# A change to a kernel

A Trainium2 kernel in Tile. Each change is traced through the code before it is run; then its result is given, and at the end why.

## The inputs

From the reference program:

~~~python
D_MODEL = 1024
BATCH = 1
SEQ = 1024
DEPTH = 1
MEM_LEN = 256
RET_HEADS = 8
RET_DK = 64
RET_DV = 64
RET_CHUNK = 128
RET_WIDTH = RET_HEADS * RET_DV
RET_THETA_BASE = 10000.0
DIFF_HEADS = 4
DIFF_DQK = 64
DIFF_DV = 2 * DIFF_DQK
DIFF_WIDTH = DIFF_HEADS * DIFF_DV
Q_BLOCK = 128
MIX_WIDTH = RET_WIDTH + DIFF_WIDTH
RET_QK_COLS = RET_HEADS * RET_DK
DIFF_QK_COLS = DIFF_HEADS * 2 * DIFF_DQK
IN_SIZES = (RET_QK_COLS, RET_QK_COLS, RET_WIDTH, RET_WIDTH, DIFF_QK_COLS, DIFF_QK_COLS, DIFF_WIDTH)
IN_COLS = 2 * RET_QK_COLS + 2 * RET_WIDTH + 2 * DIFF_QK_COLS + DIFF_WIDTH
XATTN_HEADS = 4
XATTN_DH = D_MODEL // XATTN_HEADS
FFN_HIDDEN = -(-(8 * D_MODEL) // (3 * 256)) * 256
EPS = 1e-6
kernel_name = "hymba_retention_diffattn_memxattn_swiglu"
_drawn_inputs = setup_inputs
def setup_inputs(seed: int = 0) -> dict:
    key = jax.random.key(seed)
    ks = jax.random.split(key, 24)
    f32 = jnp.float32
    def w(k, shape, fan_in):
        return jax.random.normal(k, shape, f32) * (fan_in ** -0.5)
    def gain(k, shape):
        return 1.0 + 0.02 * jax.random.normal(k, shape, f32)
    L = DEPTH
    return {
        "x": jax.random.normal(ks[0], (BATCH, SEQ, D_MODEL), f32),
        "mem": jax.random.normal(ks[1], (BATCH, MEM_LEN, D_MODEL), f32),
        "norm_mix": gain(ks[2], (L, D_MODEL)),
        "w_in": w(ks[3], (L, D_MODEL, IN_COLS), D_MODEL),
        "diff_q_gain": gain(ks[4], (L, DIFF_DQK)),
        "diff_k_gain": gain(ks[5], (L, DIFF_DQK)),
        "diff_lambda": 0.1 * jax.random.normal(ks[6], (L, 4, DIFF_DQK), f32),
        "diff_subln": gain(ks[7], (L, DIFF_DV)),
        "group_scale": gain(ks[8], (L, MIX_WIDTH)),
        "w_out": w(ks[9], (L, MIX_WIDTH, D_MODEL), MIX_WIDTH),
        "norm_x": gain(ks[10], (L, D_MODEL)),
        "norm_mem": gain(ks[11], (L, D_MODEL)),
        "xq": w(ks[12], (L, D_MODEL, D_MODEL), D_MODEL),
        "xkv": w(ks[13], (L, D_MODEL, 2 * D_MODEL), D_MODEL),
        "xq_gain": gain(ks[14], (L, XATTN_DH)),
        "xk_gain": gain(ks[15], (L, XATTN_DH)),
        "xo": w(ks[16], (L, D_MODEL, D_MODEL), D_MODEL),
        "norm_ffn": gain(ks[17], (L, D_MODEL)),
        "w_gate": w(ks[18], (L, D_MODEL, FFN_HIDDEN), D_MODEL),
        "w_up": w(ks[19], (L, D_MODEL, FFN_HIDDEN), D_MODEL),
        "w_down": w(ks[20], (L, FFN_HIDDEN, D_MODEL), FFN_HIDDEN),
    }
def setup_inputs(seed=0):
    import zlib
    import numpy as np
    out = dict(_drawn_inputs(seed))
    spreads = {}
    factors = {'diff_q_gain': 6.183,
     'diff_k_gain': 5.316,
     'diff_subln': 5.216,
     'group_scale': 4.805,
     'norm_x': 8.0,
     'norm_mem': 8.0,
     'xq_gain': 8.0,
     'xk_gain': 8.0,
     'norm_ffn': 13.698}
    for name, (base, spread) in spreads.items():
        noise = np.random.default_rng([zlib.crc32(name.encode()), seed]).standard_normal(out[name].shape)
        drawn = base * np.exp(spread * noise) if base else spread * noise
        out[name] = __import__('jax').numpy.asarray(drawn.astype(out[name].dtype))
    for name, factor in factors.items():
        out[name] = (out[name] * factor).astype(out[name].dtype)
    return out
~~~

## The kernel

This version passes the check below. Parts that the changes do not touch are left out, as marked.

~~~python
from contextlib import ExitStack
import numpy as np
import concourse.bacc as bacc
import concourse.bass as bass
import concourse.tile as tile
from concourse import bass_utils, mybir
F32 = mybir.dt.float32
F32R = mybir.dt.float32r
I32 = mybir.dt.int32
AF = mybir.ActivationFunctionType
ALU = mybir.AluOpType
AX = mybir.AxisListType
P = 128
S = 1024
D = 1024
NT = 8
KB = 8
M = 256
HID = 2816
# ... lines 20 to 31 stand in the diff
    nc = tc.nc
    ve, sc, gp, sp = nc.vector, nc.scalar, nc.gpsimd, nc.sync
    class pe:
        @staticmethod
        def matmul(*args, **kw):
            return tc.keep_in_program_order(nc.tensor.matmul(*args, **kw))
        @staticmethod
        def transpose(*args, **kw):
            return tc.keep_in_program_order(nc.tensor.transpose(*args, **kw))
    cp = ctx.enter_context(tc.tile_pool(name="const", bufs=1))
    big = ctx.enter_context(tc.tile_pool(name="big", bufs=2))
    stp = ctx.enter_context(tc.tile_pool(name="stp", bufs=NST))
    up = ctx.enter_context(tc.tile_pool(name="up", bufs=NW))
    kvp = ctx.enter_context(tc.tile_pool(name="kvp", bufs=2))
    tp4 = ctx.enter_context(tc.tile_pool(name="tp4", bufs=NT4))
    sm = ctx.enter_context(tc.tile_pool(name="sm", bufs=2))
    drp = ctx.enter_context(tc.tile_pool(name="drp", bufs=1, space=bass.MemoryType.DRAM))
    ps_mm = ctx.enter_context(tc.tile_pool(name="ps_mm", bufs=2, space=bass.MemoryType.PSUM))
    ps_s = ctx.enter_context(tc.tile_pool(name="ps_s", bufs=2, space=bass.MemoryType.PSUM))
    ps_ms = ctx.enter_context(tc.tile_pool(name="ps_ms", bufs=2, space=bass.MemoryType.PSUM))
    def t4(name, dt=F32):
        return tp4.tile([P, 1024], dt, tag="t4", name=name)
    def kv8(name, dt=F32):
        return kvp.tile([P, 2, 1024], dt, tag="kv", name=name)
    def mm(name):
        return ps_mm.tile([P, 512], F32, tag="mm", name=name)
    def ms(name):
        return ps_ms.tile([P, 512], F32, tag="ms", name=name)
    def s2(name):
        return ps_s.tile([P, 1024], F32, tag="S", name=name)
    def small(n, tag, name):
        return sm.tile([P, n], F32, tag=tag, name=name)
    def bc(ap, n):
        return ap.unsqueeze(2).broadcast_to([ap.shape[0], ap.shape[1], n])
    def low(eng, dst, src, hi):
# ... lines 67 to 76 stand in the diff
                tc.keep_in_program_order(c)
        else:
# ... lines 79 to 90 stand in the diff
            pe.matmul(ps, l, r, start=i == 0, stop=i == n - 1)
    def rsqrt(ss, n, mean, name):
        xh = small(32, "rs_x", f"rx_{name}")[:, :n]
        y = small(32, "rs_y", f"ry_{name}")[:, :n]
        w = small(32, "rs_w", f"rw_{name}")[:, :n]
        ve.tensor_scalar(out=xh, in0=ss, scalar1=-0.5 * mean, scalar2=-0.5 * EPS, op0=ALU.mult, op1=ALU.add)
        ve.tensor_scalar(out=ss, in0=ss, scalar1=mean, scalar2=EPS, op0=ALU.mult, op1=ALU.add)
        ve.tensor_scalar(out=y.bitcast(I32), in0=ss.bitcast(I32), scalar1=1, scalar2=None,
                         op0=ALU.logical_shift_right)
        ve.tensor_scalar(out=y.bitcast(I32), in0=y.bitcast(I32), scalar1=-1, scalar2=MAGIC,
                         op0=ALU.mult, op1=ALU.add)
        for it in range(3):
# ... lines 103 to 107 left out
            dst = ss if it == 2 else y
            ve.scalar_tensor_tensor(out=dst, in0=w, scalar=1.5, in1=y, op0=ALU.add, op1=ALU.mult)
    def halves(name):
        return [big.tile([P, KB, 2, 512], F32R, tag="A", name=f"{name}{h}") for h in range(2)]
    def tok(hv, k, t):
        ap = hv[t // 4]
        o = (t % 4) * P
        return ap[:, k, 0, o:o + P], ap[:, k, 1, o:o + P]
    p1 = ExitStack()
# ... lines 117 to 123 stand in the diff
    def t4b(name):
# ... lines 125 to 135 stand in the diff
    xT = halves("xT")
# ... lines 137 to 143 stand in the diff
        st = stage(f"xs{q}_{j}")
        xst[q, j] = st.rearrange("p (k t) -> p k t", k=4)
        sp.dma_start(xst[q, j], a["xT"][:, 4 * j:4 * j + 4, 256 * q:256 * q + 256])
        if q:
            g = bc(gains[:, G_MIX + 4 * j:G_MIX + 4 * j + 4], 256)
            tc.keep_in_program_order(gp.tensor_tensor(out=xst[q, j], in0=xst[q, j], in1=g, op=ALU.mult))
    def load_x(t, stage):
        xnt[t] = stage(f"x_{t}")
        sp.dma_start(xnt[t], a["x"][t])
    def split_x(q, j):
        s3 = xst.pop((q, j))
        hv, o = xT[q // 2], 256 * (q % 2)
        if q:
            hi, lo = (hv[:, 4 * j:4 * j + 4, x, o:o + 256] for x in range(2))
            sc.copy(hi, s3)
            low(ve, lo, s3, hi)
            return
        for i in range(4):
            k = 4 * j + i
            g = gains[:, G_MIX + k:G_MIX + k + 1]
            sc.activation(hv[:, k, 0, o:o + 256], s3[:, i], AF.Copy, scale=g)
            ve.scalar_tensor_tensor(out=hv[:, k, 1, o:o + 256], in0=s3[:, i], scalar=g,
                                    in1=hv[:, k, 0, o:o + 256].bitcast(F32), op0=ALU.mult, op1=ALU.subtract)
    rstd = cp.tile([P, NT], F32, tag="rstd", name="rstd")
    rstd2 = cp.tile([P, NT], F32, tag="rstd2", name="rstd2")
    def token_norm(q):
        for t in (2 * q, 2 * q + 1):
            xt = xnt.pop(t)
            sc.activation(xt, xt, AF.Square, accum_out=rstd[:, t:t + 1])
        sl = rstd[:, 2 * q:2 * q + 2]
        with tc.high_priority():
            rsqrt(sl, 2, 1.0 / D, f"x{q}")
        ve.tensor_tensor(out=rstd2[:, 2 * q:2 * q + 2], in0=sl, in1=sl, op=ALU.mult)
# ... lines 177 to 182 left out
    ident = const(cp, "ident", (P, P))
# ... lines 184 to 199 left out
    ve.tensor_scalar(out=gx[:, 0:4], in0=gains[:, G_GS:G_GS + 4], scalar1=0.5, scalar2=None, op0=ALU.mult)
    ve.tensor_scalar(out=gx[:, 4:8], in0=gains[:, G_GS + 4:G_GS + 8], scalar1=gains[:, G_SUB:G_SUB + 1],
                     scalar2=0.8, op0=ALU.mult, op1=ALU.mult)
    ve.tensor_scalar(out=gx[:, 8:9], in0=gains[:, G_DK:G_DK + 1], scalar1=0.125, scalar2=None, op0=ALU.mult)
    ve.tensor_scalar(out=gx[:, 9:11], in0=gains[:, G_XK:G_XK + 2], scalar1=1.0 / 16, scalar2=None, op0=ALU.mult)
    ve.tensor_tensor(out=gx[:, 9:11], in0=gx[:, 9:11], in1=gains[:, G_XQ:G_XQ + 2], op=ALU.mult)
# ... lines 206 to 212 left out
    def to_mix(om, kb, gain):
        mx = []
        def half(h, last):
            pt = ms(f"mt_{kb}_{h}")
            for t in range(4):
                pe.transpose(pt[:, t * P:t * P + P], om[:, (4 * h + t) * P:(4 * h + t + 1) * P], ident)
            if last:
                sc.activation(mixT[h][:, kb, 0, :], pt, AF.Copy, scale=gain)
                ve.scalar_tensor_tensor(out=mixT[h][:, kb, 1, :], in0=pt, scalar=gain,
                                        in1=mixT[h][:, kb, 0, :].bitcast(F32), op0=ALU.mult, op1=ALU.subtract)
                return
            if h == 0:
                mx.append(t4(f"mx{kb}"))
            sc.activation(mx[0][:, 512 * h:512 * h + 512], pt, AF.Copy, scale=gain)
            if h == 1:
                sp.dma_start(mix_d[kb], mx[0])
        return [lambda last: half(0, last), lambda last: half(1, last)]
    log_g = np.log1p(-(2.0 ** (-5.0 - np.arange(8))))
    pend2, pend3 = [], []
    def cols(u, k, n, o=0, w=None):
        kk = 1024 // n
        b = n * (k % kk) + o
        w = n if w is None else w
        hi, lo = u[k // kk]
        return hi[:, b:b + w], lo[:, b:b + w]
    class Ret:
# ... lines 239 to 247 stand in the diff
            if i == 0:
                self.ps = mm(f"g_r{self.g}_{t}")
            g, ps = self.g, self.ps
            mm3(ps, [(tok(xT, k, t), cols(self.w, k, 512)) for k in (2 * i, 2 * i + 1)], start=i == 0, stop=i == 3)
            if i < 3:
                return
            A, B, qk, v = (h1(f"r{x}{g}_{t}") for x in "ABqv")
# ... lines 255 to 257 left out
            src = r32(ps[:, 0:256])
            cosb = tab[:, t, 0:1, :].broadcast_to([P, 8, 32])
            sinb = tab[:, t, 1:2, :].broadcast_to([P, 8, 32])
            A, B, dst = r32(A), r32(B), r32(qk)
            ve.tensor_tensor(out=A, in0=src, in1=cosb, op=ALU.mult)
            ve.tensor_tensor(out=B, in0=src, in1=sinb, op=ALU.mult)
            gp.tensor_tensor(out=dst[:, 0::2, :], in0=A[:, 0::2, :], in1=B[:, 1::2, :], op=ALU.subtract)
            gp.tensor_tensor(out=dst[:, 1::2, :], in0=A[:, 1::2, :], in1=B[:, 0::2, :], op=ALU.add)
            sc.activation(v, ps[:, 256:384], AF.Copy, scale=rstd[:, t:t + 1])
            sc.activation(self.rg[:, t * P:t * P + P], ps[:, 384:512], AF.Copy, scale=rstd[:, t:t + 1])
# ... lines 268 to 298 left out
        def m3(self, n):
# ... lines 300 to 308 left out
            if n < NT - 1:
                for h in range(2):
                    q = slice(64 * h, 64 * h + 64)
                    dst = Rs[n % 2][q, q]
                    kv = sk[q, 128 + 64 * h:192 + 64 * h]
# ... lines 314 to 340 left out
    class Diff:
        def __init__(self, g, w):
            self.g, self.w = g, w
            self.kT = kv8(f"dkT{g}", F32R)
            self.kv = kvp.tile([P, NT, 2 * P], F32, tag="kv", name=f"dkv{g}")
            self.o = t4b(f"do{g}")
            self.q, self.ks, self.ss = {}, {}, {}
        def qgemm(self, p, i):
# ... lines 349 to 353 left out
            hv, o = xT[p // 2], 256 * (p % 2)
# ... lines 355 to 370 left out
        def gemm(self, t, i):
            if t % 2 == 0:
# ... lines 373 to 375 left out
                k0, k1 = 4 * (i - 2), 4 * (i - 1)
            else:
                k0, k1 = 2 * i, 2 * i + 2
# ... lines 379 to 402 left out
        def e3(self, t):
            tp = ms(f"dkt{self.g}_{t}")
            pe.transpose(tp[:, 0:P], self.ks.pop(t), ident)
            dst = slice(P * t, P * t + P)
# ... lines 407 to 410 left out
        def m1(self, i):
            g = self.g
            qh, ql, _ = self.q[i // 2]
# ... lines 414 to 417 left out
            nmx, Z, rz, cf = (sm.tile([P, 2], F32, tag=x, bufs=3, name=f"{x}{nm}") for x in ("nmx", "Z", "rz", "cf"))
# ... lines 419 to 421 left out
            for x in range(len(prods) + 2):
                for m in range(2):
                    y = x - 2 * m
                    if 0 <= y < len(prods):
                        c0, j = prods[y]
# ... lines 427 to 429 left out
            for m in range(2):
# ... lines 431 to 434 left out
                pt = t4(f"p{nm}_{m}")
                sc.activation(pt[:, :n], s[:, :n], AF.Exp, bias=nmx[:, m:m + 1], scale=rq[:, m:m + 1],
                              accum_out=Z[:, m:m + 1])
# ... lines 438 to 446 left out
        def m2(self, i, p0):
            nm = f"{self.g}_{i}"
            self.aT = t4(f"aT{nm}")
            for b in range(0, i + 1, 4):
# ... lines 451 to 454 left out
                dst = self.aT[:, b * P:(b + nb) * P]
# ... lines 456 to 478 left out
    class Mem:
        def __init__(self):
            self.h, self.l = ([t4(f"memT{x}{i}", F32R) for i in range(2)] for x in "hl")
            for j in range(2):
                st = raw(f"memTs{j}")
                sp.dma_start(st, a["memT"][:, 4 * j:4 * j + 4, :].rearrange("p k t -> p (k t)"))
                for i in range(4):
                    k = 4 * j + i
                    gm = gains[:, G_MEM + k:G_MEM + k + 1]
                    sl = slice(256 * i, 256 * i + 256)
                    sc.activation(self.h[j][:, sl], st[:, sl], AF.Copy, scale=gm)
                    ve.scalar_tensor_tensor(out=self.l[j][:, sl], in0=st[:, sl], scalar=gm,
                                            in1=self.h[j][:, sl].bitcast(F32), op0=ALU.mult, op1=ALU.subtract)
            self.rm = cp.tile([P, 2], F32, tag="rm", name="rm")
            for t in range(2):
                mt = t4(f"mem{t}")
                sp.dma_start(mt, a["mem"][t])
                sc.activation(mt, mt, AF.Square, accum_out=self.rm[:, t:t + 1])
            rsqrt(self.rm, 2, 1.0 / D, "m")
            self.kn = kv8("kn")
            self.vx = kv8("vx")
            self.ssk = small(8, "ssk", "ssk")
# ... lines 501 to 507 stand in the diff
                self.load(c + 2)
            if h == 0:
                self.ps = mm(f"xkv_{c}_{t}")
            ps = self.ps
            b = lambda k: slice(256 * (k % 4) + t * P, 256 * (k % 4) + t * P + P)
            mm3(ps[:, 0:256], [((self.h[k // 4][:, b(k)], self.l[k // 4][:, b(k)]), cols(self.u[c], k, 256))
                               for k in range(4 * h, 4 * h + 4)], start=h == 0, stop=h == 1)
            if h == 0:
                return
            dst = (self.kn if c < 4 else self.vx)[:, t, 256 * (c % 4):256 * (c % 4) + 256]
            sc.activation(dst, ps[:, 0:256], AF.Copy, scale=self.rm[:, t:t + 1])
            if c < 4:
                sq = h1(f"ksq{c}_{t}")
                sc.activation(sq, dst, AF.Square, accum_out=self.ssk[:, 4 * t + c:4 * t + c + 1])
# ... lines 522 to 544 left out
    def gemm(n, parts=range(4)):
# ... lines 546 to 556 left out
    def load_mix(i):
# ... lines 558 to 560 left out
        st = raw(f"mixs{kb}")
        sp.dma_start(st, mix_d[kb])
        for h in range(2):
            sl = slice(512 * h, 512 * h + 512)
            sc.copy(mixT[h][:, kb, 0, :], st[:, sl])
            low(ve, mixT[h][:, kb, 1, :], st[:, sl], mixT[h][:, kb, 0, :])
    def run_fin(last=False):
# ... lines 568 to 591 left out
    tc.keep_in_program_order(ve.tensor_tensor(out=lp, in0=lamv[:, 0::2, :], in1=lamv[:, 1::2, :], op=ALU.mult))
    ve.tensor_reduce(out=lsum, in_=lp, axis=AX.X, op=ALU.add)
    sc.activation(lsum, lsum, AF.Exp)
    ve.tensor_tensor(out=neglam, in0=lsum[:, 1:2], in1=lsum[:, 0:1], op=ALU.subtract)
    ve.tensor_scalar(out=neglam, in0=neglam, scalar1=-0.2, scalar2=None, op0=ALU.add)
# ... lines 597 to 599 left out
    for n in range(64):
# ... lines 601 to 611 left out
        gemm(n + LEAD, (0,))
        call("e1", n + LEAD - (1 if n else 2))
        gemm(n + LEAD, (1,))
        if n == 0:
# ... lines 616 to 621 left out
            gp.tensor_tensor(out=tab.rearrange("p t a b -> p t (a b)"), in0=tab.rearrange("p t a b -> p t (a b)"),
# ... lines 623 to 625 left out
        gemm(n + LEAD, (2,))
        run_fin()
        gemm(n + LEAD, (3,))
        drain(pend3)
        call("e3", n + LEAD - 2)
    while len(fins) > 2:
        run_fin(True)
    for n in range(64 + LEAD, 72):
        gemm(n)
        if n > 65 + LEAD:
# ... lines 636 to 668 stand in the diff
        return g
    grow = gain_row("g_x")
    hT = [None, None]
    mend = []
    def put(dst, name, t):
# ... lines 674 to 693 stand in the diff
        uo = [unit(U_XO + 2 * h + i, f"xo{h}_{i}") for i in range(2)]
        vh = tp4.tile([P, 2, 2, 256], F32R, tag="t4", name=f"xv{h}")
        vsl = vx[:, :, 256 * h:256 * h + 256]
        sc.copy(vh[:, :, 0, :], vsl)
        low(gp, vh[:, :, 1, :], vsl, vh[:, :, 0, :])
        hd[h] = [uq, uo, vh, None]
    def head_k(h):
        kT = tp4.tile([P, 2, 2, 256], F32R, tag="t4", name=f"xkT{h}")
        tp = ms(f"xkt{h}")
        for i in range(2):
            for t in range(2):
                pe.transpose(tp[:, i * 256 + t * P:i * 256 + t * P + P],
                             kn[:, t, 256 * h + i * P:256 * h + i * P + P], ident)
        for i in range(2):
            gk = gx[:, 9 + i:10 + i]
            sc.activation(kT[:, i, 0, :], tp[:, i * 256:i * 256 + 256], AF.Copy, scale=gk)
            ve.scalar_tensor_tensor(out=kT[:, i, 1, :], in0=tp[:, i * 256:i * 256 + 256], scalar=gk,
                                    in1=kT[:, i, 0, :].bitcast(F32), op0=ALU.mult, op1=ALU.subtract)
        hd[h][3] = kT
    def two(ap):
        return ap.rearrange("p (i t) -> p i t", i=2)
    def part2(name, src):
        t = tp4.tile([P, 2, 2, 256], F32R, tag="t4", name=name)
        sc.copy(t[:, :, 0, :], src)
        low(ve, t[:, :, 1, :], src, t[:, :, 0, :])
        return t
    st = {}
    def xG(n):
# ... lines 722 to 725 left out
        hv, o = hT[p // 2], 256 * (p % 2)
        ps = s2(f"xq{n}")[:, 0:512]
# ... lines 728 to 730 left out
        sq = hfp.tile([P, 512], F32, tag="xsq", bufs=1, name=f"xsq{n}")
        qT = part2(f"xqT{n}", two(ps))
        sc.activation(sq, ps, AF.Square)
        ve.tensor_tensor(out=sq[:, 0:256], in0=sq[:, 0:256], in1=sq[:, 256:512], op=ALU.add)
        st[n] = [qT, sq]
# ... lines 736 to 743 left out
        st[n] = [qT, rq]
    def xS(n):
# ... lines 746 to 753 left out
        nmx, Z = small(2, "xnm", f"xm{n}"), small(2, "xZ", f"xZ{n}")
        ve.tensor_reduce(out=nmx, in_=two(s[:, 0:512]), axis=AX.X, op=ALU.max, negate=True)
        ve.tensor_tensor(out=nmx, in0=nmx, in1=rq, op=ALU.mult)
        pr = hfp.tile([P, 512], F32, tag="xp", bufs=1, name=f"xp{n}")
        for e in range(2):
            sc.activation(pr[:, 256 * e:256 * e + 256], s[:, 256 * e:256 * e + 256], AF.Exp,
                          bias=nmx[:, e:e + 1], scale=rq[:, e:e + 1], accum_out=Z[:, e:e + 1])
        ve.reciprocal(Z, Z)
        ve.tensor_tensor(out=two(pr), in0=two(pr), in1=bc(Z, 256), op=ALU.mult)
        st[n] = pr
    def xT_(n):
        pr = st[n]
        tp = ms(f"xpt{n}")
        for mt in range(2):
            for e in range(2):
                pe.transpose(tp[:, 256 * mt + e * P:256 * mt + e * P + P],
                             pr[:, 256 * e + mt * P:256 * e + mt * P + P], ident)
        st[n] = part2(f"xpT{n}", two(tp))
    def xO(n):
        pT, vh = st[n], hd[n // 4][2]
        ot = ms(f"xot{n}")
        for i in range(2):
            mm3(ot[:, 256 * i:256 * i + 256],
# ... lines 777 to 783 stand in the diff
            t = 2 * p + e
            ps = mm(f"xo{n}_{e}_{c}")
            mm3(ps, [((oT[:, i, 0, e * P:e * P + P], oT[:, i, 1, e * P:e * P + P]),
# ... lines 787 to 794 stand in the diff
    head_k(0)
    mend.pop(0)(mm)
    xR(0)
    for n in range(15):
        old = list(mend)
        mend.clear()
        xS(n)
        xG(n + 1)
        if n == 11:
            hd["g"] = gain_row("g_ffn")
        xT_(n)
# ... lines 806 to 878 stand in the diff
    inv = f(1.0) / (f(10000.0) ** np.linspace(0.0, 1.0, half, dtype=f))
    ang = np.arange(S, dtype=f)[:, None] * inv.astype(f)[None, :]
    tab = np.stack([np.cos(ang.astype(np.float64)), np.sin(ang.astype(np.float64))], axis=1)
    tab = tab.reshape(NT, P, 2, half).transpose(1, 0, 2, 3)
    log_g = np.log1p(-(2.0 ** (-5.0 - np.arange(8))))
    i = np.arange(P)
    xi = np.exp(log_g[:, None] * (i + 1.0))
    xi = np.repeat(xi.reshape(4, 2, 1, P), 64, axis=2).reshape(4, P, P).transpose(1, 0, 2)
    zeta = (np.exp(log_g[:, None] * (127.0 - i)) / 8).T
    msk = np.where(i[None, :, None] <= i[None, None, :], np.exp(-log_g[:, None, None] * (i[None, :, None] + 1.0)), 0.0) / 8
    msk = msk.reshape(4, 2, P, P).transpose(2, 0, 1, 3)
    causal = np.where(i[None, :] <= i[:, None], 0.0, -1e30)
    ones = np.stack([i < 64, i >= 64, i >= 0], axis=1)
    r = {"tab": tab, "xi": xi, "zeta": zeta, "msk": msk, "ident": np.eye(P), "causal": causal, "ones": ones}
    return {k: np.ascontiguousarray(v, dtype=f) for k, v in r.items()}
def layout(x, mem, norm_mix, w_in, diff_q_gain, diff_k_gain, diff_lambda, diff_subln, group_scale, w_out,
# ... lines 895 to 898 left out
    r["x"] = x.reshape(NT, P, D)
    r["xT"] = x.T.reshape(KB, P, S).transpose(1, 0, 2)
    r["mem"] = mem.reshape(2, P, D)
    r["memT"] = mem.T.reshape(KB, P, M).transpose(1, 0, 2)
    w = w_in[0]
    cut = lambda o, c, i: w[:, o + c * i:o + c * i + c]
    def units(m):
        n = m.shape[1]
        kk = 1024 // n
        return m.reshape(KB // kk, kk, P, n).transpose(0, 2, 1, 3).reshape(KB // kk, P, 1024)
    u = []
    for g in range(4):
        u.append(units(np.concatenate([cut(512 * s, 128, g) for s in range(4)], axis=1)))
    for g in range(4):
        u.append(units(cut(2048, 128, g)))
        u.append(units(np.concatenate([cut(2560, 128, g), cut(3072, 128, g)], axis=1)))
    for c in range(2):
        u.append(units(w_out[0][:, 512 * c:512 * c + 512]))
    for c in range(8):
        u.append(units(xkv[0][:, 256 * c:256 * c + 256]))
    for c in range(4):
        u.append(units(xq[0][:, 256 * c:256 * c + 256]))
    u.append(xo[0].reshape(KB, P, D))
    for j in range(NH):
        for m in (w_gate[0], w_up[0]):
            u.append(units(m[:, j * P:j * P + P]))
    u.append(w_down[0].reshape(NH, P, D))
    r["w"] = np.concatenate(u)
    assert r["w"].shape == (NU, P, 1024)
    col = lambda v: v.reshape(-1, P).T
    dup = lambda v: np.concatenate([v, v])[:, None]
    r["gains"] = np.concatenate([col(norm_mix[0]), col(norm_mem[0]), col(group_scale[0]), col(diff_subln[0]),
                                 dup(diff_q_gain[0]), dup(diff_k_gain[0]), col(xq_gain[0]), col(xk_gain[0])], axis=1)
    r["g_x"] = np.broadcast_to(norm_x[0], (P, D))
    r["g_ffn"] = np.broadcast_to(norm_ffn[0], (P, D))
# ... lines 934 to 940 stand in the diff
    with tile.TileContext(nc) as tc:
        with ExitStack() as ctx:
            body(ctx, tc, aps, out)
    return nc
def kernel(**inputs):
    arrays = layout(**{k: np.asarray(v) for k, v in inputs.items()})
    nc = build(arrays)
# ... lines 948 to 951 left out
    return r.results[0]["out_0_dram"].reshape(1, S, D)
~~~

## The check

Each version is built for the chip and then run in the instruction-level simulator with its race detector on. The run must end, and the outputs must be finite and agree with the reference within bounds. A version can fail by a data race, a semaphore race, a deadlock, NaN or inf, wrong values, a read of memory that it has not written, or a refusal by the build. The simulator fills memory that was never written with NaN and refuses most reads of bytes that still belong to an earlier tile. Tile gives a tile its slot at its first write; tiles of one tag take their slots in the order in which the code first writes them, while other ready work may be reordered; a deadlock over slots is found when the kernel is built.

## Change 1, to the kernel above

~~~diff
--- before.py
+++ after.py
@@ -20,12 +20,12 @@
 NH = HID // P
 EPS = 1e-6
 MAGIC = 0x5F3759DF
-FFN_CHUNKS = [4, 4, 4, 4, 4, 2]
+NP = NH // 2
 G_MIX, G_MEM, G_GS, G_SUB, G_DQ, G_DK, G_XQ, G_XK = 0, 8, 16, 24, 25, 26, 27, 29
 NG = 31
 U_RET, U_DIF, U_OUT, U_KV, U_XQ, U_XO, U_GU, U_DN = 0, 16, 28, 36, 52, 60, 68, 112
 NU = 134
-NW, NST, NT4, NH1, NH5, LEAD = 11, 3, 6, 12, 8, 4
+NW, NST, NT4, NH1, NH5, LEAD = 9, 3, 6, 12, 8, 4
 AT_R = (0, 2, 3, 5)
 AT_D = (0, 2, 3)
 def body(ctx, tc, a, out):
@@ -67,10 +67,15 @@
         eng.tensor_tensor(out=dst, in0=src, in1=hi.bitcast(F32), op=ALU.subtract)
     def raw(name):
         return stp.tile([P, 1024], F32, tag="st", name=name)
+    ntp_ = [None]
     def unit(i, name, eng=None, pool=None, heng=None, stage=raw, pin=False):
         st = stage(f"st_{name}")
         sp.dma_start(st, a["w"][i])
-        hi, lo = ((pool or up).tile([P, 1024], F32R, tag="w", name=f"u{x}_{name}") for x in "hl")
+        if pool is ntp_[0] and pool is not None:
+            t = pool.tile([P, 2, 1024], F32R, tag="nt", name=f"u_{name}")
+            hi, lo = t[:, 0], t[:, 1]
+        else:
+            hi, lo = ((pool or up).tile([P, 1024], F32R, tag="w", name=f"u{x}_{name}") for x in "hl")
         if heng is None:
             c = sc.copy(hi, st)
             if pin:
@@ -79,12 +84,12 @@
             heng.tensor_copy(hi, st)
         low(eng or gp, lo, st, hi)
         return hi, lo
-    def mm3(ps, pairs, start=True, stop=True):
+    def mm3(ps, pairs, start=True, stop=True, **kw):
         n = len(pairs)
         for i, ((lh, ll), (rh, rl)) in enumerate(pairs):
-            pe.matmul(ps, lh, rh, start=start and i == 0, stop=False)
-            pe.matmul(ps, lh, rl, start=False, stop=False)
-            pe.matmul(ps, ll, rh, start=False, stop=stop and i == n - 1)
+            pe.matmul(ps, lh, rh, start=start and i == 0, stop=False, **kw)
+            pe.matmul(ps, lh, rl, start=False, stop=False, **kw)
+            pe.matmul(ps, ll, rh, start=False, stop=stop and i == n - 1, **kw)
     def mmf(ps, pairs):
         n = len(pairs)
         for i, (l, r) in enumerate(pairs):
@@ -117,7 +122,7 @@
     c1 = p1.enter_context(tc.tile_pool(name="c1", bufs=1))
     h1p = p1.enter_context(tc.tile_pool(name="h1p", bufs=NH1))
     h5p = p1.enter_context(tc.tile_pool(name="h5p", bufs=NH5))
-    uqp = p1.enter_context(tc.tile_pool(name="uqp", bufs=2))
+    uqp = p1.enter_context(tc.tile_pool(name="uqp", bufs=4))
     t4p = p1.enter_context(tc.tile_pool(name="t4p", bufs=3))
     def h1(name, dt=F32):
         return h1p.tile([P, 256], dt, tag="h1", name=name)
@@ -125,11 +130,11 @@
         return t4p.tile([P, 1024], F32, tag="t4b", name=name)
     def h5(name):
         return h5p.tile([P, P], F32, tag="h5", name=name)
-    def const(pool, name, shape, eng=gp):
+    def const(pool, name, shape, eng=sc):
         t = pool.tile(list(shape), F32, tag=name, name=name)
         eng.dma_start(t, a[name])
         return t
-    gains = const(cp, "gains", (P, NG), eng=sc)
+    gains = const(cp, "gains", (P, NG))
     lam_t = c1.tile([P, 384], F32, tag="lam", name="lam_t")
     lamv = lam_t[:, 0:256].rearrange("p (a d) -> p a d", a=4)
     sc.dma_start(lamv, a["lamv"])
@@ -137,7 +142,7 @@
     order = [("d", 0), ("r", 0), ("d", 1), ("r", 1), ("d", 2), ("r", 2), ("d", 3), ("r", 3)]
     def load_part(kind, g, i):
         if kind == "r":
-            return unit(U_RET + 4 * g + i, f"r{g}_{i}", eng=gp, pin=True)
+            return unit(U_RET + 4 * g + i, f"r{g}_{i}", eng=gp, pool=up if i else uqp, pin=True)
         return unit(U_DIF + 3 * g + i, f"d{g}_{i}", pool=uqp if i == 0 else up, pin=True)
     xst, xnt = {}, {}
     def load_xT(q, j, stage):
@@ -239,9 +244,9 @@
         def __init__(self, g, w):
             self.g, self.w = g, w
             self.msk = c1.tile([P, 2, P], F32, tag="msk", bufs=2, name=f"msk{g}")
-            gp.dma_start(self.msk, a["msk"][:, g])
+            sp.dma_start(self.msk, a["msk"][:, g])
             self.xi = c1.tile([P, P], F32, tag="xi", bufs=2, name=f"xi{g}")
-            gp.dma_start(self.xi, a["xi"][:, g])
+            sp.dma_start(self.xi, a["xi"][:, g])
             self.o, self.rg = t4b(f"ro{g}"), t4b(f"rg{g}")
             self.st = {}
         def gemm(self, t, i):
@@ -501,7 +506,7 @@
             self.u = {}
         def load(self, c):
             if c < 8:
-                self.u[c] = [unit(U_KV + 2 * c + i, f"kv{c}_{i}", eng=ve if i else gp, pin=c < 1) for i in range(2)]
+                self.u[c] = [unit(U_KV + 2 * c + i, f"kv{c}_{i}", eng=ve if i else gp, pool=up if i else uqp, pin=c < 1) for i in range(2)]
         def gemm(self, c, i):
             t, h = divmod(i, 2)
             if i == 0:
@@ -636,33 +641,36 @@
             run_fin(True)
     kn, vx = mem.kn, mem.vx
     p1.close()
-    bp = ctx.enter_context(tc.tile_pool(name="bp", bufs=1))
-    xr = bp.tile([P, NT, D], F32, tag="B", name="xr")
-    xnp = ctx.enter_context(tc.tile_pool(name="xnp", bufs=2))
-    hfp = ctx.enter_context(tc.tile_pool(name="hfp", bufs=2))
+    p2 = ExitStack()
+    bp = p2.enter_context(tc.tile_pool(name="bp", bufs=1))
+    xr2 = [bp.tile([P, 2, D], F32, tag="B", bufs=4, name=f"xr{t}") for t in range(4)]
+    xr = [xr2[t // 2][:, t % 2] for t in range(NT)]
+    xnp = p2.enter_context(tc.tile_pool(name="xnp", bufs=2))
+    hfp = p2.enter_context(tc.tile_pool(name="hfp", bufs=2))
+    ntp = ntp_[0] = p2.enter_context(tc.tile_pool(name="ntp", bufs=2))
     def add_res(t, c, ps):
-        sl = xr[:, t, 512 * c:512 * c + 512]
+        sl = xr[t][:, 512 * c:512 * c + 512]
         ve.tensor_tensor(out=sl, in0=ps, in1=sl, op=ALU.add)
     def xnp_tile(name):
         return xnp.tile([P, 1024], F32, tag="xn", name=name)
-    def normed(dst, t, grow, name, pool=None):
+    def normed(t, grow, name, pool=None):
         r = small(1, "rn", f"r_{name}")
         xn = (pool or xnp_tile)(f"xn_{name}")
-        sc.activation(xn, xr[:, t, :], AF.Square, accum_out=r)
+        sc.activation(xn, xr[t], AF.Square, accum_out=r)
         rsqrt(r, 1, 1.0 / D, name)
-        ve.scalar_tensor_tensor(out=xn, in0=xr[:, t, :], scalar=r, in1=grow, op0=ALU.mult, op1=ALU.mult)
-        def fin(pool=None):
-            hv, o = dst[t // 4], (t % 4) * P
-            n = KB if pool is None else KB // 2
-            for k0 in range(0, KB, n):
-                pt = (pool or s2)(f"tr_{name}_{k0}")
-                for k in range(n):
-                    pe.transpose(pt[:, k * P:k * P + P], xn[:, (k0 + k) * P:(k0 + k + 1) * P], ident)
-                p3 = pt.rearrange("p (k t) -> p k t", t=P)
-                ks = slice(k0, k0 + n)
-                sc.copy(hv[:, ks, 0, o:o + P], p3)
-                low(ve, hv[:, ks, 1, o:o + P], p3, hv[:, ks, 0, o:o + P])
-        return fin
+        ve.scalar_tensor_tensor(out=xn, in0=xr[t], scalar=r, in1=grow, op0=ALU.mult, op1=ALU.mult)
+        return xn
+    def to_hT(t, xn, pool=None):
+        n = KB if pool is None else KB // 2
+        hv, o = hT[t // 4], (t % 4) * P
+        for k0 in range(0, KB, n):
+            pt = (pool or s2)(f"tr_x{t}_{k0}")
+            for k in range(n):
+                pe.transpose(pt[:, k * P:k * P + P], xn[:, (k0 + k) * P:(k0 + k + 1) * P], ident)
+            p3 = pt.rearrange("p (k t) -> p k t", t=P)
+            ks = slice(k0, k0 + n)
+            sc.copy(hv[:, ks, 0, o:o + P], p3)
+            low(ve, hv[:, ks, 1, o:o + P], p3, hv[:, ks, 0, o:o + P])
     def gain_row(name):
         g = t4(name)
         sp.dma_start(g, a[name])
@@ -674,20 +682,50 @@
         if t % 4 == 0:
             dst[t // 4] = big.tile([P, KB, 2, 512], F32R, tag="A", name=f"{name}{t // 4}")
     for c in range(2):
-        u = [unit(U_OUT + 4 * c + i, f"wo{c}_{i}", eng=ve if i % 2 else gp) for i in range(4)]
+        u = [unit(U_OUT + 4 * c + i, f"wo{c}_{i}", eng=ve if i % 2 else gp, pool=ntp if c and i < 2 else None)
+             for i in range(4)]
         for t in range(NT):
             ps = mm(f"wo_{c}_{t}")
             mm3(ps, [(tok(mixT, k, t), cols(u, k, 512)) for k in kord])
             xt = t4(f"xres_{c}_{t}")[:, 0:512]
             sp.dma_start(xt, a["x"][t][:, 512 * c:512 * c + 512])
-            ve.tensor_tensor(out=xr[:, t, 512 * c:512 * c + 512], in0=ps, in1=xt, op=ALU.add)
+            ve.tensor_tensor(out=xr[t][:, 512 * c:512 * c + 512], in0=ps, in1=xt, op=ALU.add)
             if c == 0:
                 continue
             put(hT, "hT", t)
-            mend.append(normed(hT, t, grow, f"x{t}", pool=t4 if t % 2 else None))
+            xn = normed(t, grow, f"x{t}", pool=t4 if t % 2 else None)
+            mend.append(lambda pool=None, t=t, xn=xn: to_hT(t, xn, pool))
             if t in (3, 4, 5, 6):
                 mend.pop(0)(ms)
-    h3 = [None, None]
+    xns, bsrc, bt = [], {}, {}
+    def b_sums(p):
+        ev, od = xns
+        xns.clear()
+        eng = gp if p < 3 else ve
+        T1, T2, T4 = (hfp.tile([P, 512], F32, tag=f"bs{i}", bufs=1, name=f"bs{p}_{i}") for i in (1, 2, 4))
+        T3 = od[:, 0:512]
+        for dst, l, r in ((T1, od[:, 0:512], ev[:, 0:512]), (T2, od[:, 512:1024], T1), (T4, ev[:, 512:1024], T2),
+                          (T3, od[:, 512:1024], od[:, 0:512])):
+            eng.tensor_tensor(out=dst, in0=l, in1=r, op=ALU.subtract)
+        bsrc[p] = {1: ev[:, 0:512], 2: ev[:, 512:1024], 3: od[:, 512:1024], 5: T1, 6: T2, 7: T3, 4: T4}
+    def b_tiles(f):
+        if f in (1, 2, 3, 7):
+            if "B" not in bt:
+                bt["B"] = [big.tile([P, 4, 4, 512], F32R, tag="A", name=f"B{x}") for x in "lh"]
+            return [t[:, (1, 2, 3, 7).index(f)] for t in bt["B"]]
+        if f not in bt:
+            pool, tag, n = {5: (kvp, "kv", None), 6: (ntp, "nt", None), 4: (bp, "B", 4)}[f]
+            bt[f] = [pool.tile([P, 4, 512], F32R, tag=tag, bufs=n, name=f"B{f}{x}") for x in "lh"]
+        return bt[f]
+    def b_part(p, f, pool, eng=None):
+        pt = pool(f"bt{p}_{f}")
+        for k in range(4):
+            pe.transpose(pt[:, k * P:k * P + P], bsrc[p][f][:, k * P:k * P + P], ident)
+        p3 = pt.rearrange("p (k t) -> p k t", t=P)
+        lo, hi = (x[:, :, P * p:P * p + P] for x in b_tiles(f))
+        sc.copy(hi, p3)
+        low(ve, lo, p3, hi)
+    res_d = [drp.tile([P, D], F32, tag=f"res{t}", name=f"res_d{t}") for t in range(NT)]
     hd = {}
     def head(h):
         uq = [unit(U_XQ + 2 * h + i, f"xq{h}_{i}") for i in range(2)]
@@ -777,7 +815,7 @@
                 [((vh[:, mt, 0, i * P:i * P + P], vh[:, mt, 1, i * P:i * P + P]), (pT[:, mt, 0, :], pT[:, mt, 1, :]))
                  for mt in range(2)])
         st[n] = part2(f"xoT{n}", two(ot))
-    def xX(n, parts=range(4)):
+    def xX(n, parts=range(4), mm=mm):
         h, p = divmod(n, 4)
         oT, uo = st[n], hd[h][1]
         for e, c in [divmod(i, 2) for i in parts]:
@@ -787,8 +825,10 @@
                       cols(uo[i:i + 1], 0, 1024, 512 * c, 512)) for i in range(2)])
             add_res(t, c, ps)
             if h == 3 and c == 1:
-                put(h3, "h3T", t)
-                mend.append(normed(h3, t, hd["g"], f"f{t}"))
+                sp.dma_start(res_d[t], xr[t])
+                xns.append(normed(t, hd["g"], f"f{t}"))
+                if e:
+                    b_sums(p)
     mend.pop(0)(mm)
     xG(0)
     mend.pop(0)(mm)
@@ -806,73 +846,212 @@
         if n == 0:
             old[0](mm)
         else:
-            for i in range(2):
-                if old:
-                    old[i]()
-                xX(n - 1, (2 * i,))
-                if i:
+            for i in range(4):
+                if i == 3:
                     xR(n + 1)
-                xX(n - 1, (2 * i + 1,))
+                xX(n - 1, (i,))
+                if n == 14:
+                    b_part(0, (1, 2, 3)[i] if i < 3 else 7, ms)
         if n % 4 == 3:
             head_k(n // 4 + 1)
         xO(n)
         if n == 0:
             xR(n + 1)
     xS(15)
+    b_part(0, 5, ms)
     xX(14, (0, 1))
-    mend.pop(0)()
+    b_part(0, 6, mm)
+    b_part(0, 4, ms)
     xX(14, (2, 3))
+    for i, f in enumerate((1, 2, 3)):
+        b_part(1, f, (mm, ms)[i % 2])
     xT_(15)
-    mend.pop(0)()
-    j0 = 0
-    for ci, cn in enumerate(FFN_CHUNKS):
-        gts, ugs = [None] * cn, {}
-        def gate_up(jj, h, mid={}):
-            j = j0 + jj
-            if h == 0:
-                ugs[jj] = [unit(U_GU + 2 * j + i, f"gu{j}_{i}") for i in range(2)]
-                if jj < 2:
-                    kvt = kv8(f"gT{j}", F32R)
-                    gts[jj] = (kvt[:, 0], kvt[:, 1])
-                else:
-                    gts[jj] = (t4(f"gTh{j}", F32R), t4(f"gTl{j}", F32R))
-            ug, gt = ugs[jj], gts[jj]
-            ps = s2(f"gu{j}_{h}")
+    for i, f in enumerate((5, 6, 7, 4)):
+        b_part(1, f, (mm, ms)[i % 2])
+    def add(eng, dst, x, y):
+        eng.tensor_tensor(out=dst, in0=x, in1=y, op=ALU.add)
+    def sub(eng, dst, x, y):
+        eng.tensor_tensor(out=dst, in0=x, in1=y, op=ALU.subtract)
+    class Forms:
+        def __init__(self, j):
+            self.j, self.fs = j, {}
+            self.g, self.u = (raw(f"gu{j}_{i}") for i in range(2))
+            sp.dma_start(self.g, a["w"][U_GU + 2 * j])
+            sp.dma_start(self.u, a["w"][U_GU + 2 * j + 1])
+            self.form(1, self.g[:, 0:512], gp)
+            self.form(2, self.g[:, 512:1024], gp)
+        def form(self, f, src, eng):
+            self.fs[f] = t = up.tile([P, 2, 512], F32R, tag="w", name=f"f{f}_{self.j}")
+            sc.copy(t[:, 0], src)
+            low(eng, t[:, 1], src, t[:, 0])
+        def sums(self):
+            j, g, u = self.j, self.g, self.u
+            A11, A12, A21, A22 = g[:, 0:512], g[:, 512:1024], u[:, 0:512], u[:, 512:1024]
+            sa, sb = t4(f"sa{j}"), t4(f"sb{j}")
+            S1, S2, S4, S3 = sa[:, 0:512], sa[:, 512:1024], sb[:, 0:512], sb[:, 512:1024]
+            add(ve, S1, A21, A22)
+            self.form(5, S1, gp)
+            sub(ve, S2, S1, A11)
+            self.form(6, S2, ve)
+            sub(ve, S4, A12, S2)
+            self.form(3, S4, gp)
+            sub(ve, S3, A11, A21)
+            self.form(7, S3, ve)
+            self.form(4, A22, gp)
+    wT = {}
+    def w_forms(p):
+        r1, r2 = (raw(f"wd{p}_{i}") for i in range(2))
+        for i, r in enumerate((r1, r2)):
+            sp.dma_start(r, a["w"][U_DN + 2 * p + i])
+        x, y = t4(f"wTa{p}"), t4(f"wTb{p}")
+        B11, B12, B21, B22 = r1[:, 0:512], r1[:, 512:1024], r2[:, 0:512], r2[:, 512:1024]
+        sub(ve, x[:, 0:512], B12, B11)
+        sub(ve, x[:, 512:1024], B22, x[:, 0:512])
+        sub(ve, y[:, 0:512], B22, B12)
+        sub(ve, y[:, 512:1024], B21, x[:, 512:1024])
+        d = drp.tile([2, P, 1024], F32, tag=f"wT{p}", name=f"wT_d{p}")
+        sp.dma_start(d[0], x)
+        sp.dma_start(d[1], y)
+        wT[p] = d
+    gF, Gs = {}, {}
+    def g_forms(p):
+        g1, g2 = Gs.pop(2 * p), Gs.pop(2 * p + 1)
+        A11, A21, A12, A22 = g1[:, 0:512], g1[:, 512:1024], g2[:, 0:512], g2[:, 512:1024]
+        x, y = xnp_tile(f"gSa{p}"), xnp_tile(f"gSb{p}")
+        d = drp.tile([4, P, 1024], F32, tag=f"gF{p}", name=f"gF_d{p}")
+        sp.dma_start(d[0][:, 0:512], A11)
+        sp.dma_start(d[1], g2)
+        add(ve, x[:, 0:512], A21, A22)
+        sub(ve, x[:, 512:1024], x[:, 0:512], A11)
+        sub(ve, y[:, 0:512], A11, A21)
+        sub(ve, y[:, 512:1024], A12, x[:, 512:1024])
+        sp.dma_start(d[2], x)
+        sp.dma_start(d[3], y)
+        gF[p] = d
+    class GU:
+        def __init__(self, j):
+            self.j, self.forms = j, Forms(j)
+            self.fs = self.forms.fs
+            self.xz, self.y = s2(f"xz{j}"), mm(f"y{j}")
+            self.G = self.U = None
+        def prod(self, f, c=slice(0, 512)):
+            z = f in (3, 5)
+            ps = self.y[:, c] if f == 2 else self.xz[:, 512 * z + c.start:512 * z + c.stop]
+            A, (bl, bh) = self.fs[f], b_tiles(f)
+            mm3(ps, [((A[:, 0, P * kk:P * kk + P], A[:, 1, P * kk:P * kk + P]), (bh[:, kk, c], bl[:, kk, c]))
+                     for kk in range(4)], start=f in (1, 2, 5), skip_group_check=f not in (1, 2, 5))
+        def after(self, f, c=slice(0, 512)):
+            X, Z = self.xz[:, c], self.xz[:, 512 + c.start:512 + c.stop]
+            if self.G is None and f == 2:
+                self.G = t4(f"G{self.j}")
+            if self.U is None and f == 5:
+                self.U = hfp.tile([P, 512], F32, tag="xsq" if self.j % 2 else "xp", bufs=1, name=f"U{self.j}")
+            if f == 1 or f in (6,) or (f != 5 and self.G is None):
+                return
+            if f == 5:
+                sc.copy(self.U[:, c], Z)
+                return
+            G1, G2 = self.G[:, c], self.G[:, 512 + c.start:512 + c.stop]
+            U = self.U[:, c] if self.U is not None else None
+            if f == 2:
+                sc.copy(G1, self.y[:, c])
+                add(ve, G1, X, G1)
+                sc.activation(G1, G1, AF.Silu)
+            if f == 3:
+                sc.copy(G2, Z)
+                add(ve, G2, X, G2)
+                sc.activation(G2, G2, AF.Silu)
+            if f == 7:
+                add(ve, U, X, U)
+                gp.tensor_tensor(out=G2, in0=G2, in1=U, op=ALU.mult)
+            if f == 4:
+                ve.tensor_tensor(out=G1, in0=X, in1=G1, op=ALU.mult)
+                Gs[self.j] = self.G
+                if self.j % 2 and c.stop == 512:
+                    g_forms(self.j // 2)
+        def go(self, f, c=slice(0, 512)):
+            self.prod(f, c)
+            self.after(f, c)
+    c0, c1, call_ = slice(0, 256), slice(256, 512), slice(0, 512)
+    o = GU(0)
+    o.go(1, c0)
+    xO(15)
+    o.go(2, c0)
+    for i, f in enumerate((1, 2, 3, 5)):
+        b_part(2, f, (mm, ms)[i % 2])
+    xX(15, (0, 1), ms)
+    for i, f in enumerate((6, 7, 4)):
+        b_part(2, f, (mm, ms)[i % 2])
+    xX(15, (2, 3), ms)
+    o.forms.sums()
+    o.go(5, c0)
+    o.prod(6, c0)
+    o.go(3, c0)
+    for i, f in enumerate((1, 2)):
+        b_part(3, f, (mm, ms)[i % 2])
+    o.go(7, c0)
+    for i, f in enumerate((3, 5, 6, 7, 4)):
+        if i == 2:
+            o.go(4, c0)
+        b_part(3, f, (ms, mm)[i % 2])
+    for f in (1, 2, 5):
+        o.go(f, c1)
+    o.prod(6, c1)
+    o.go(3, c1)
+    for j in range(NH):
+        n = GU(j + 1) if j + 1 < NH else None
+        if n:
+            n.forms.sums()
+            n.go(1)
+        o.go(7, c1 if j == 0 else call_)
+        if n:
+            n.go(2)
+        o.go(4, c1 if j == 0 else call_)
+        if j % 2 == 0:
+            w_forms(j // 2)
+        if n:
+            n.go(5)
+            n.prod(6)
+            n.go(3)
+        o = n
+    res = [bp.tile([P, 2, D], F32, tag="B", bufs=4, name=f"res{t}") for t in range(4)]
+    res = [res[t // 2][:, t % 2] for t in range(NT)]
+    for t in range(NT):
+        sp.dma_start(res[t], res_d[t])
+    xs_ = [s2(f"dx{i}") for i in range(2)]
+    X = [xs_[i // 2][:, 512 * (i % 2):512 * (i % 2) + 512] for i in range(4)]
+    Y = [(mm, ms)[i // 2](f"dy{i}") for i in range(4)]
+    gsrc = {1: (0, 0), 2: (1, 0), 4: (1, 1), 5: (2, 0), 6: (2, 1), 7: (3, 0), 3: (3, 1)}
+    wsrc = {5: (0, 0), 6: (0, 1), 7: (1, 0), 4: (1, 1)}
+    outs = {1: [(X, 0, 0)], 2: [(Y, 0, 0, 1)], 6: [(X, 0, 1)], 5: [(Y, 1, 1)], 7: [(X, 1, 1, 1)],
+            3: [(Y, 0, 1, 1)], 4: [(X, 1, 0, 1)]}
+    h5_ = lambda i: slice(512 * i, 512 * i + 512)
+    for f in (1, 2, 6, 5, 7, 3, 4):
+        bank = Y if f in (2, 5, 3) else X
+        for p in range(NP):
+            s_ = raw(f"ds{f}_{p}")
+            d, x = gsrc[f]
+            sp.dma_start(s_[:, 0:512], gF[p][d][:, h5_(x)])
+            if f in wsrc:
+                d, x = wsrc[f]
+                sp.dma_start(s_[:, 512:1024], wT[p][d][:, h5_(x)])
+            else:
+                sp.dma_start(s_[:, 512:1024], a["w"][U_DN + 2 * p + (f > 1)][:, h5_(f == 3)])
+            hi, lo = (up.tile([P, 1024], F32R, tag="w", name=f"d{x}{f}_{p}") for x in "hl")
+            sc.copy(hi, s_)
+            low(ve, lo, s_, hi)
             for i in range(4):
-                if i in mid:
-                    mid[i]()
-                ks = range(4 * (i % 2), 4 * (i % 2) + 4)
-                mm3(ps[:, 512 * (i // 2):512 * (i // 2) + 512],
-                    [(cols(ug[i // 2:i // 2 + 1], k, P), (h3[h][:, k, 0, :], h3[h][:, k, 1, :])) for k in ks],
-                    start=i % 2 == 0, stop=i % 2 == 1)
-            sl = t4(f"sl{j}_{h}")[:, 0:512]
-            hs = slice(512 * h, 512 * h + 512)
-            sc.activation(sl, ps[:, 0:512], AF.Silu)
-            ve.tensor_tensor(out=sl, in0=ps[:, 512:1024], in1=sl, op=ALU.mult)
-            sc.copy(gt[0][:, hs], sl)
-            low(gp, gt[1][:, hs], sl, gt[0][:, hs])
-        if ci == 0:
-            gate_up(0, 0, {2: lambda: xO(15)})
-            for i in range(2):
-                mend.pop(0)(mm)
-                xX(15, (2 * i, 2 * i + 1))
-            gate_up(1, 0, {2: lambda: mend.pop(0)(mm), 3: lambda: mend.pop(0)(mm)})
-            gate_up(0, 1)
-            gate_up(1, 1)
-        for jj in range(0 if ci else 2, cn):
-            gate_up(jj, 0)
-            gate_up(jj, 1)
-        wd = [unit(U_DN + j0 + i, f"dn{j0 + i}") for i in range(cn)]
-        for t in range(NT):
-            for c in range(2):
-                ps = mm(f"dn{ci}_{t}_{c}")
-                mm3(ps, [((gts[i][0][:, t * P:t * P + P], gts[i][1][:, t * P:t * P + P]),
-                          cols(wd[i:i + 1], 0, 1024, 512 * c, 512))
-                         for i in range(cn)])
-                add_res(t, c, ps)
-                if ci == len(FFN_CHUNKS) - 1:
-                    sp.dma_start(out[t][:, 512 * c:512 * c + 512], xr[:, t, 512 * c:512 * c + 512])
-        j0 += cn
+                sl = slice(P * i, P * i + P)
+                mm3(bank[i], [((hi[:, sl], lo[:, sl]), (hi[:, 512:1024], lo[:, 512:1024]))],
+                    start=p == 0 and f in (1, 2, 5), stop=p == NP - 1, skip_group_check=f not in (1, 2, 5))
+        for b_, e, c, *last in outs[f]:
+            for i in range(4):
+                t = 2 * i + e
+                dst = res[t][:, h5_(c)]
+                add(ve, dst, b_[i], dst)
+                if last:
+                    sp.dma_start(out[t][:, h5_(c)], dst)
+    p2.close()
 def consts():
     f = np.float32
     half = 32
@@ -934,7 +1113,7 @@
     r["lamv"] = np.broadcast_to(diff_lambda[0][None], (P, 4, 64))
     return {k: np.ascontiguousarray(v) for k, v in r.items()}
 def build(arrays):
-    nc = bacc.Bacc("TRN2", target_bir_lowering=False, num_devices=1)
+    nc = bacc.Bacc("TRN2", target_bir_lowering=False, num_devices=1, dynamic_dma_scratch_size=1024)
     aps = {k: nc.dram_tensor(f"in_{k}_dram", v.shape, mybir.dt.from_np(v.dtype), kind="ExternalInput").ap()
            for k, v in arrays.items()}
     out = nc.dram_tensor("out_0_dram", (NT, P, D), F32, kind="ExternalOutput").ap()
~~~

### Trace

1. Hunks in order.
 - Constants: `FFN_CHUNKS` goes, `NP = 11` comes, NW 11→9.
 - `unit`: a branch for pool `ntp`, one tile [P,2,1024], tag "nt".
 - `mm3` forwards keywords.
 - `uqp` 2→4 slots. Ret unit 0 and each kv unit 0 move into it.
 - `const`, `msk` and `xi` DMAs move off gp.
 - `xr` becomes four [P,2,D] tiles, tag "B". `normed` returns xn, and `to_hT` splits off.
 - wo c=1, units 0 and 1, go to `ntp`.
 - `b_sums`, `b_tiles`, `b_part` and `res_d` are new.
 - The FFN becomes Forms/GU/w_forms/g_forms plus a seven-product down projection.
 - `build`: scratch 1024.

2. Space. Old phase two, in KiB: big 64, stp 12, up 44, kvp 16, tp4 24, xr 32, xnp 8, xsq and xp 4 = 204. It passed under about 208 (the Trainium skill's SBUF page: 224 active less 16 of descriptor scratch), so const, sm and unseen tags take under 4 KiB. New: 64+12+36+16+24+32+8, hfp 2+2+3·2=10, ntp 16 = 218 KiB = 223,232 bytes. Adding under 4,096 gives under 227,328. The limit with 1,024 of scratch is about 229,376−1,024, roughly 228,000. It fits. Phase one gains 8 in uqp and loses 8 in up. PSUM keeps 2+4+2 banks.

3. Does the small scratch starve a gp DMA? Every printed gp `dma_start` has moved to sc or sp. The left-out lines 177–212 cannot be examined.

4. Phase-one slots. Formerly up held d 4 + r 8 = 12 against 11, so the last lo waited for the previous group. Now it is d 4 + r 6 = 10 against 9: again only the last lo waits. uqp holds two unit-0 pairs, so d1 needs d0's pair and r1 needs r0's. kv: `load(c+2)` at `gemm(c,0)` waits for c's pair, and PE has c and c+1 already. Closed.

5. wo and heads with nine slots. wo c=0 takes 8, and c=1 takes 4 in up and both nt slots, with `hi, lo = t[:, 0], t[:, 1]` sliceable by `cols`. At a head change uo(h) 4 + uq(h+1) 4 = 8. uq is written before uo, and xX(4h+3) then frees uo(h). No cycle.

6. mend count: 8 appended, 4 popped at t=3..6, 3 before the loop, and the last by `old[0](mm)` at n=0. Later trips have nothing to pop, and the old pops are gone.

7. B algebra. With ev = even token tile and od = odd: T1=B12−B11, T2=B22−T1, T4=B21−T2, T3=B22−B12. T3 overwrites od[:,0:512] only after T1 read it, and its own read is elementwise in place. A side: `units` with n=128 lays out eight k blocks, so g[:,0:512] is gate k 0–3, A11; g's second half is A12; u gives A21 and A22. S1=A21+A22, S2=S1−A11, S4=A12−S2, S3=A11−A21, stored under 5, 6, 3, 7. Winograd's pairs match, with T4's sign turned so that product 4 is added.

8. GU accumulation. X takes 1, 6, 7, 4; Z takes 5, 3; y takes 2. G1=silu(P1+P2), read from X before 6 adds. U=P5. G2=silu(P1+P6+P5+P3). After 7, U=X+P5 is the odd up value and G2 is multiplied by it. After 4, X is the even up value and multiplies G1. Each DVE add has one PSUM input, and the gp multiply is all SBUF.

9. Does a start in a column half clear live bits? The PSUM page of the Trainium skill says a first-matmul flag clears the bits of the whole bank on the quadrants written, not the data. For j=0, all c0 products through `o.go(4, c0)` precede `o.go(1, c1)` on the ordered PE; y and Z likewise finish c0 first. The c1 columns are then overwritten and their bits set before 6, 7, 4 add. Closed.

10. Slots of xn and B at the seam. b_sums(0) comes from xX(12) at n=13. At n=14, normed(2) comes at i=1 while ev0 and od0 fill xnp; `b_part(0,2)` on PE frees ev0 without needing normed(2). normed(3) waits for `b_part(0,7)`, likewise independent. T1/T2/T4 for p=1 wait for b_part(0,5), (0,6), (0,4), all before b_part(1,·). Tag "A": `bt["B"]` needs hT, last read by xG(15), earlier in the same trip. Tag "kv": kn and vx end with head 3, by n=11, so B5 fits. Tag "nt": the wo units are done, so B6 fits. Tag "B": B4 hi takes xr0 and lo takes xr1 after normed(3). Could lo hold up PE? Only through an ms slot, and normed(3) depends on nothing after it.

11. GU(0) start. up: uo(3) 4 + forms 1,2 = 6; 5, 6, 3 fill 9; 7 and 4 wait for xX(15), which PE already has. mm: y0 holds one bank until `go(2, c1)` and b_part uses the other; xX(15) was passed `ms`. normed(6) needs ev2, freed by b_part(2,1) and (2,2) before it; normed(7) needs od2, freed by b_part(2,7) before `xX(15,(2,3))`.

12. Steady trip, j=10. Live: forms 7,4 of 10 and seven of 11 = 9, exactly NW. n.go(1) frees the first, so GU(12).form(1) has room. xz: GU(12) takes GU(10)'s slot after its go(4). t4: G10, G11, sa, sb, x, y at most, six; sa/sb need only form slots that PE frees. raw: g,u then r1,r2 pass through three. U alternates xp/xsq, freed by go(7). Last trip, j=21: n is None, 7 and 4 run, and g_forms(10) fires; w_forms ran for p=0..10.

13. Down projection. gF: d[0] first half A11, d[1] A12|A22, d[2] S1|S2, d[3] S3|S4; gsrc reads only written halves. wT: T1|T2, T3|T4; f=1 reads unit 2p columns 0, f=2 unit 2p+1 columns 0, f=3 its columns 512. Outs: C11=X(1)+Y(2); C12=X(1,6)+Y(5,3); C22=Y(5)+X(1,6,7); C21=X through 4. The stores follow each last add. Position i matches t=2i+e since b_part writes columns P·p. Starts occur only at f=1,2,5, p=0. res takes the xr2, xr3 and B4 slots, filled from `res_d`, which Tile tracks as a DRAM tile like `mix_d`.

14. Names: `c1` is rebound to a slice only after Ret's uses; the comprehension rebinding `res` reads the old list. Riskiest access: the B4 and `bt["B"]` writes into xr and hT slots, closed by the earlier xG(15) and normed(3). A pass is forecast; the residue is the tight slots and space and the unseen lines.

Verdict before the run: it passes the check (chance of passing: 82 in 100).

### Result

The version passed the check. It also gave the right result on a Trainium2 chip.

## Why change 1 passed

A near version deadlocked:

~~~text
DeadlockException: Deadlock detected!
Tile gu1_1_10860 (needed by I-10862, InstDMACopy from kernel.py::872) is waiting for a slot of tag 'st' of pool 'stp' (bufs=3); all of that tag's slots are held by gu0_0_10488, gu0_1_10489, gu1_0_10859.
Tile xqT15_10154 (needed by I-10155, InstTensorCopy from kernel.py::749) is waiting for a slot of tag 't4' of pool 'tp4' (bufs=6); all of that tag's slots are held by bsx0_10060, bsy0_10061, g_ffn_9643, xkT3_9706, xoT13_10079, xv3_9585.
If the tiles on a line above must be live at the same time, raise bufs= for their tag or give some of them another tag.
  line 1108, in kernel: nc = build(arrays)
  line 1102, in build: with tile.TileContext(nc) as tc:
~~~

From that version to this one (the hunks that bear on the fault; 14 others are left out):

~~~diff
--- before.py
+++ after.py
@@ -697,6 +703,6 @@
         xns.clear()
         eng = gp if p < 3 else ve
-        x, y = t4(f"bsx{p}"), t4(f"bsy{p}")
-        T1, T2, T3, T4 = x[:, 0:512], x[:, 512:1024], y[:, 0:512], y[:, 512:1024]
+        T1, T2, T4 = (hfp.tile([P, 512], F32, tag=f"bs{i}", bufs=1, name=f"bs{p}_{i}") for i in (1, 2, 4))
+        T3 = od[:, 0:512]
         for dst, l, r in ((T1, od[:, 0:512], ev[:, 0:512]), (T2, od[:, 512:1024], T1), (T4, ev[:, 512:1024], T2),
                           (T3, od[:, 512:1024], od[:, 0:512])):
@@ -867,28 +873,30 @@
     def sub(eng, dst, x, y):
         eng.tensor_tensor(out=dst, in0=x, in1=y, op=ALU.subtract)
-    def a_forms(j):
-        g, u = (raw(f"gu{j}_{i}") for i in range(2))
-        sp.dma_start(g, a["w"][U_GU + 2 * j])
-        sp.dma_start(u, a["w"][U_GU + 2 * j + 1])
-        A11, A12, A21, A22 = g[:, 0:512], g[:, 512:1024], u[:, 0:512], u[:, 512:1024]
-        sa, sb = t4(f"sa{j}"), t4(f"sb{j}")
-        S1, S2, S4, S3 = sa[:, 0:512], sa[:, 512:1024], sb[:, 0:512], sb[:, 512:1024]
-        fs = {}
-        def form(f, src, eng):
-            fs[f] = t = up.tile([P, 2, 512], F32R, tag="w", name=f"f{f}_{j}")
+    class Forms:
+        def __init__(self, j):
+            self.j, self.fs = j, {}
+            self.g, self.u = (raw(f"gu{j}_{i}") for i in range(2))
+            sp.dma_start(self.g, a["w"][U_GU + 2 * j])
+            sp.dma_start(self.u, a["w"][U_GU + 2 * j + 1])
+            self.form(1, self.g[:, 0:512], gp)
+            self.form(2, self.g[:, 512:1024], gp)
+        def form(self, f, src, eng):
+            self.fs[f] = t = up.tile([P, 2, 512], F32R, tag="w", name=f"f{f}_{self.j}")
             sc.copy(t[:, 0], src)
             low(eng, t[:, 1], src, t[:, 0])
-        form(1, A11, gp)
-        form(2, A12, gp)
-        add(ve, S1, A21, A22)
-        form(5, S1, gp)
-        sub(ve, S2, S1, A11)
-        form(6, S2, ve)
-        sub(ve, S4, A12, S2)
-        form(3, S4, gp)
-        sub(ve, S3, A11, A21)
-        form(7, S3, ve)
-        form(4, A22, gp)
-        return fs
+        def sums(self):
+            j, g, u = self.j, self.g, self.u
+            A11, A12, A21, A22 = g[:, 0:512], g[:, 512:1024], u[:, 0:512], u[:, 512:1024]
+            sa, sb = t4(f"sa{j}"), t4(f"sb{j}")
+            S1, S2, S4, S3 = sa[:, 0:512], sa[:, 512:1024], sb[:, 0:512], sb[:, 512:1024]
+            add(ve, S1, A21, A22)
+            self.form(5, S1, gp)
+            sub(ve, S2, S1, A11)
+            self.form(6, S2, ve)
+            sub(ve, S4, A12, S2)
+            self.form(3, S4, gp)
+            sub(ve, S3, A11, A21)
+            self.form(7, S3, ve)
+            self.form(4, A22, gp)
     wT = {}
     def w_forms(p):
@@ -967,4 +984,5 @@
         b_part(2, f, (mm, ms)[i % 2])
     xX(15, (2, 3), ms)
+    o.forms.sums()
     o.go(5, c0)
     o.prod(6, c0)
~~~

The tightest place is tag 't4' (six slots) at n == 14. In the near version `b_sums(0)` wrote T1 to T4 into `t4(f"bsx{p}"), t4(f"bsy{p}")`. The message lists bsx0, bsy0, g_ffn, xkT3, xoT13 and xv3 as holding all six while xqT15 waits. The last readers of bsx0 and bsy0, `b_part(0, 5, ms)` to `b_part(0, 4, ms)`, stand behind `xS(15)` on the program-ordered PE, and `xS(15)` needs xqT15. xkT3, xv3 and g_ffn also wait for readers in `xS(15)` or behind it. The printed lines do not show why xoT13 stays held; its last reader is the last `xX(n - 1, (i,))`, after `xR(n + 1)`, whose body is left out. With all six held, the cycle is closed.

Here T1, T2, T4 have their own `hfp` tags and `T3 = od[:, 0:512]`, so the same set leaves two t4 slots.

The 'st' line is likely a consequence: `a_forms` wrote sa0 and sb0, also 't4' tiles, behind xqT15, so gu0_0 and gu0_1 still had readers outstanding. This version also defers them to `o.forms.sums()` after `xX(15, (2, 3), ms)`.

The deciding rule comes from the code and the message: the slots of a tag must not all be held by tiles whose last readers are queued behind the tile waiting for one. The simulator and the chip both passed.

The trace in hindsight. Step 10 came nearest: it follows T1/T2/T4 and od0 to their readers, but never counts 't4' at xqT15, where the near version locked.

Step 12 is false in "G10, G11, sa, sb, x, y at most, six". In trip 11, `n.go(2)` asks for G12 before `o.go(4, ...)` runs `g_forms(5)`, so with wTa5 and wTb5 still being stored the demand is seven. It passes because sa12, sb12, x and y are released without needing G12.

Step 3 rested on left-out lines and step 2 inferred the unseen const and sm bytes; the passing check settles both, and the build settles the tight slots.

To carry over. When tiles move between tags of a nearly full pool, list the holders of that tag at each later first write, and, where they fill all its slots, check that not every holder's last access waits, directly or through other work, for the waiting tile.
